# A change to a kernel

A Trainium2 kernel in Tile for eight cores. Each change is traced through the code before it is run; then its result is given, and at the end why.

## The inputs

From the reference program:

~~~python
D_MODEL = 2048
BATCH = 1
SEQ = 256
DEPTH = 2
Q_BLOCK = 128
HALF_WIDTH = D_MODEL // 2
HEAD_DIM_SB = 128
N_HEADS_SB = HALF_WIDTH // HEAD_DIM_SB
N_HEADS_DSA = 16
HEAD_DIM_DSA = HALF_WIDTH // N_HEADS_DSA
N_HEADS_IDX = 8
HEAD_DIM_IDX = 64
TOPK_MAX = 256
N_HEADS_DIL = 16
HEAD_DIM_DIL = D_MODEL // N_HEADS_DIL
DILATED_CONFIGS = ((128, 1), (512, 4), (2048, 16))
N_BUCKETS = 32
BUCKET_MAX_DIST = 2048
N_BIAS_HEADS = 16
D_FF = 4 * D_MODEL
N_EVEN = (DEPTH + 1) // 2
N_ODD = DEPTH // 2
DN_ALPHA = (2 * DEPTH) ** 0.25
DN_BETA = (8 * DEPTH) ** -0.25
LN_EPS = 1e-5
NEG = -1e30
EVEN_WIDTHS = (HALF_WIDTH, HALF_WIDTH, HALF_WIDTH,
               HALF_WIDTH, HALF_WIDTH, HALF_WIDTH,
               N_HEADS_IDX * HEAD_DIM_IDX, HEAD_DIM_IDX,
               N_HEADS_IDX)
EVEN_IN = sum(EVEN_WIDTHS)
ODD_IN = 3 * N_HEADS_DIL * HEAD_DIM_DIL
kernel_name = 'hybrid_stickbreak_dsa_dilated_deepnorm'
_drawn_inputs = setup_float32
def setup_float32(seed: int = 0) -> dict:
    key = jax.random.key(0)
    ks = jax.random.split(key, 12)
    f32 = jnp.float32
    even_scale = np.concatenate([
        np.ones(2 * HALF_WIDTH), np.full(HALF_WIDTH, DN_BETA),
        np.ones(2 * HALF_WIDTH), np.full(HALF_WIDTH, DN_BETA),
        np.ones(N_HEADS_IDX * HEAD_DIM_IDX + HEAD_DIM_IDX + N_HEADS_IDX)]).astype(np.float32)
    odd_scale = np.concatenate([np.ones(2 * D_MODEL), np.full(D_MODEL, DN_BETA)]).astype(np.float32)
    x = jax.random.normal(ks[0], (BATCH, SEQ, D_MODEL), f32)
    even_w_in = jax.random.normal(ks[1], (N_EVEN, D_MODEL, EVEN_IN), f32) * (D_MODEL ** -0.5) * jnp.asarray(even_scale)
    even_w_out = jax.random.normal(ks[2], (N_EVEN, 2 * HALF_WIDTH, D_MODEL), f32) * ((2 * HALF_WIDTH) ** -0.5 * DN_BETA)
    odd_w_in = jax.random.normal(ks[3], (N_ODD, D_MODEL, ODD_IN), f32) * (D_MODEL ** -0.5) * jnp.asarray(odd_scale)
    odd_w_out = jax.random.normal(ks[4], (N_ODD, D_MODEL, D_MODEL), f32) * (D_MODEL ** -0.5 * DN_BETA)
    rel_bias = jax.random.normal(ks[5], (N_BUCKETS, N_BIAS_HEADS), f32) * 0.5
    ln_mix_g = 1.0 + 0.05 * jax.random.normal(ks[6], (DEPTH, D_MODEL), f32)
    ln_mix_b = 0.02 * jax.random.normal(ks[7], (DEPTH, D_MODEL), f32)
    ffn_w1 = jax.random.normal(ks[8], (DEPTH, D_MODEL, D_FF), f32) * (D_MODEL ** -0.5 * DN_BETA)
    ffn_w2 = jax.random.normal(ks[9], (DEPTH, D_FF, D_MODEL), f32) * (D_FF ** -0.5 * DN_BETA)
    ln_ffn_g = 1.0 + 0.05 * jax.random.normal(ks[10], (DEPTH, D_MODEL), f32)
    ln_ffn_b = 0.02 * jax.random.normal(ks[11], (DEPTH, D_MODEL), f32)
    return {'x': x, 'even_w_in': even_w_in, 'even_w_out': even_w_out,
            'odd_w_in': odd_w_in, 'odd_w_out': odd_w_out, 'rel_bias': rel_bias,
            'ln_mix_g': ln_mix_g, 'ln_mix_b': ln_mix_b, 'ffn_w1': ffn_w1, 'ffn_w2': ffn_w2,
            'ln_ffn_g': ln_ffn_g, 'ln_ffn_b': ln_ffn_b}
def setup_float32(seed=0):
    import zlib
    import numpy as np
    out = dict(_drawn_inputs(seed))
    spreads = {}
    factors = {'rel_bias': 2.79}
    for name, (base, spread) in spreads.items():
        noise = np.random.default_rng([zlib.crc32(name.encode()), seed]).standard_normal(out[name].shape)
        drawn = base * np.exp(spread * noise) if base else spread * noise
        out[name] = __import__('jax').numpy.asarray(drawn.astype(out[name].dtype))
    for name, factor in factors.items():
        out[name] = (out[name] * factor).astype(out[name].dtype)
    return out
def setup_inputs():
    return {k: jnp.asarray(v).astype(jnp.bfloat16) for k, v in setup_float32(0).items()}
~~~

## The kernel

This version passes the check below.

~~~python
import math
import ml_dtypes
import numpy as np
import concourse.bass as bass
from concourse import mybir
BF = mybir.dt.bfloat16
F32 = mybir.dt.float32
ALU = mybir.AluOpType
ACT = mybir.ActivationFunctionType
AX = mybir.AxisListType
GROUPS = [list(range(8))]
ALL8 = ("core_a", "core_b", "hbm")
NEG = -1e30
TAKEN = -3e38
ALPHA = 4.0 ** 0.25
EPS = 1e-5
def input_shard_spec():
    return {
        "ffn_w1": (None, None, ALL8),
        "ffn_w2": (None, ALL8, None),
        "odd_w_out": (None, ALL8, None),
    }
def _bucket(dist):
    d_f = np.maximum(dist, 1).astype(np.float32)
    large = 16 + (np.log(d_f / np.float32(16)) / np.float32(math.log(2048 / 16)) * np.float32(16)).astype(np.int32)
    large = np.minimum(large, 31)
    return np.where(dist < 16, dist, large)
def _constants():
    i = np.arange(128)
    s, t = i[:, None], i[None, :]
    c = np.arange(256)[None, :]
    b = np.zeros((128, 1056), np.float32)
    b[:, 0:128] = np.eye(128)
    b[:, 128:256] = np.eye(128)[::-1]
    b[:, 256:272] = (s % 16) == np.arange(16)[None, :]
    b[:, 272:400] = np.where(s >= t, NEG, 0.0)
    b[:, 400:528] = np.where(s >= t, -1.0, 0.0)
    b[:, 528:784] = np.where(c > 128 + s, NEG, 0.0)
    b[:, 784:912] = np.where(s // 8 == t // 8, 1.0 / 2048, 0.0)
    b[:, 912:1056] = np.arange(144)[None, :] == 8 * (s % 16) + 7
    m = np.arange(384)
    d = 255 - m
    onehot = (_bucket(np.maximum(d, 0))[None, :] == np.arange(32)[:, None]).astype(np.float32)
    count = (d <= 128).astype(np.float64) + (d % 4 == 0) + (d % 16 == 0)
    lncount = np.where((d >= 0) & (count > 0), np.log(np.maximum(count, 1)), NEG)
    rows = np.zeros((2, 768), np.float32)
    rows[:, 0:384] = np.where(d >= 0, 0.0, NEG)
    rows[:, 384:768] = lncount
    return b.astype(ml_dtypes.bfloat16), onehot.astype(ml_dtypes.bfloat16), rows
def kernel(tc, ins, outs):
    nc = tc.nc
    out = outs[0]
    V, S, T, G, D = nc.vector, nc.scalar, nc.tensor, nc.gpsimd, nc.sync
    cb, coh, crows = _constants()
    cb_d = nc.inline_tensor(cb, name="cb")
    coh_d = nc.inline_tensor(coh, name="coh")
    crows_d = nc.inline_tensor(crows, name="crows")
    rvec_d = nc.dram_tensor("rvec", [3, 2, 384], BF)
    pid = D.partition_id()
    vpid = V.partition_id()
    S.preload_act_table_set("natural_log_exp_and_others")
    import contextlib
    with contextlib.ExitStack() as es:
        const = es.enter_context(tc.sbuf_pool(name="const", bufs=1))
        wp = es.enter_context(tc.sbuf_pool(name="wp", bufs=1))
        act = es.enter_context(tc.sbuf_pool(name="act", bufs=1))
        pmm = es.enter_context(tc.psum_pool(name="pmm", bufs=3))
        pat = es.enter_context(tc.psum_pool(name="pat", bufs=3))
        psm = es.enter_context(tc.psum_pool(name="psm", bufs=2))
        wdmas = []
        last_pe, after = [None], [None]
        SYNC = mybir.DependencyInfo(mybir.DependencyClass.Sync, mybir.DependencyReason.DATA)
        def wload(dst, src, depth=3):
            i = D.dma_start(out=dst, in_=src)
            if len(wdmas) >= depth:
                tc.add_manual_dep(i.ins, wdmas[-depth].ins.name, SYNC, reason="keep the DMA queues short")
            for gate in (last_pe[0], after[0]):
                if gate is not None:
                    tc.add_manual_dep(i.ins, gate.ins.name, SYNC, reason="load between exchanges")
            wdmas.append(i)
            return i
        def MM(*args, **kw):
            last_pe[0] = T.matmul(*args, **kw)
        def T_(shape, dt, name, bufs=None, tag=None):
            return act.tile(shape, dt, name=name, tag=tag or name, bufs=bufs)
        cbt = const.tile([128, 272], BF, name="cbt")
        S.dma_start(out=cbt[:], in_=cb_d[:, 0:272])
        ident, anti, sel = cbt[:, 0:128], cbt[:, 128:256], cbt[:, 256:272]
        xin = wp.tile([128, 2, 2048], BF, name="xin", tag="big", bufs=10)
        for h in range(2):
            for q in range(2):
                D.dma_start(out=xin[:, h, q * 1024:(q + 1) * 1024],
                            in_=ins["x"][0, h * 128:(h + 1) * 128, q * 1024:(q + 1) * 1024])
        win = ins["even_w_in"][0]
        wI = wp.tile([128, 16, 136], BF, name="wI")
        wD = wp.tile([128, 16, 384], BF, name="wD", tag="wq", bufs=2)
        wB = wp.tile([128, 16, 384], BF, name="wB", tag="wq", bufs=2)
        def cols(src, start, n, k0, k1):
            return src[k0 * 128:k1 * 128, bass.ds(start, n)].rearrange("(a p) f -> p a f", p=128)
        wload(wI[:, :, 0:64], cols(win, 6144 + pid * 64, 64, 0, 16))
        wload(wI[:, :, 64:136], win[:, 6656:6728].rearrange("(a p) f -> p a f", p=128))
        oht = const.tile([32, 384], BF, name="oht")
        S.dma_start(out=oht[:], in_=coh_d[:, :])
        rowst = const.tile([2, 768], F32, name="rowst")
        S.dma_start(out=rowst[:], in_=crows_d[:, :])
        relt = const.tile([32, 2], BF, name="relt")
        D.dma_start(out=relt[:], in_=ins["rel_bias"][:, bass.ds(pid * 2, 2)])
        cct = const.tile([128, 784], BF, name="cct")
        D.dma_start(out=cct[:], in_=cb_d[:, 272:1056])
        negm, causal = cct[:, 0:128], cct[:, 256:512]
        gbt = const.tile([128, 128], BF, name="gbt")
        for j, n in enumerate(("ln_mix_g", "ln_mix_b", "ln_ffn_g", "ln_ffn_b")):
            G.dma_start(out=gbt[j * 32:(j + 1) * 32, :], in_=ins[n][:, :].rearrange("l (k p) -> (l k) p", p=128))
        ones = const.tile([128, 128], F32, name="ones")
        negO = const.tile([128, 128], F32, name="negO")
        negL = const.tile([128, 128], F32, name="negL")
        same = const.tile([128, 128], F32, name="same")
        alphaI = const.tile([128, 128], F32, name="alphaI")
        G.tensor_copy(same[:], cct[:, 512:640])
        G.tensor_scalar(out=alphaI[:], in0=ident, scalar1=ALPHA, scalar2=None, op0=ALU.mult)
        place = cct[:, 640:784]
        gbrow = const.tile([128, 2, 256], BF, name="gbrow")
        G.memset(ones[:], 1.0 / 2048)
        G.memset(negO[:], -1.0)
        G.tensor_copy(negL[:], cct[:, 128:256])
        ones, negO, negL = ones[:], negO[:], negL[:]
        for base, w in ((0, wB), (3072, wD)):
            for j in range(3):
                for q in range(2):
                    wload(w[:, q * 8:q * 8 + 8, j * 128:(j + 1) * 128],
                          cols(win, base + 1024 * j + pid * 128, 128, q * 8, q * 8 + 8))
        wout0 = ins["even_w_out"][0]
        wO0 = wp.tile([128, 2, 2048], BF, name="wO0")
        wload(wO0[:, 0, :], wout0[bass.ds(pid * 128, 128), :])
        wload(wO0[:, 1, :], wout0[bass.ds(pid * 128 + 1024, 128), :])
        W = {}
        pending = []
        def queue_ffn(l):
            w1, w2 = ins["ffn_w1"][l], ins["ffn_w2"][l]
            for q in range(4):
                for e in range(2):
                    def emit(q=q, e=e):
                        if e == 0:
                            W[f"w1{l}", q] = wp.tile([128, 16, 256], BF, name=f"w1_{l}_{q}", tag="big", bufs=10)
                        wload(W[f"w1{l}", q][:, e * 8:e * 8 + 8, :],
                              w1[e * 1024:e * 1024 + 1024, q * 256:q * 256 + 256].rearrange("(a p) f -> p a f", p=128), 2)
                    pending.append((f"w1{l}", emit))
            for q in range(4):
                for e in range(2):
                    def emit(q=q, e=e):
                        if e == 0:
                            W[f"w2{l}", q] = wp.tile([128, 8, 512], BF, name=f"w2_{l}_{q}", tag="big", bufs=10)
                        wload(W[f"w2{l}", q][:, e * 4:e * 4 + 4, :],
                              w2[e * 512:e * 512 + 512, q * 512:q * 512 + 512].rearrange("(a p) f -> p a f", p=128), 2)
                    pending.append((f"w2{l}", emit))
        queue_ffn(0)
        win1 = ins["odd_w_in"][0]
        for q in range(2):
            for j in range(3):
                def emit(q=q, j=j):
                    if j == 0:
                        W["in1", q] = wp.tile([128, 8, 768], BF, name=f"wI1{q}", tag="wq", bufs=2)
                    wload(W["in1", q][:, :, j * 256:(j + 1) * 256], cols(win1, j * 2048 + pid * 256, 256, q * 8, q * 8 + 8), 2)
                pending.append(("in1", emit))
        for e in range(2):
            def emit(e=e):
                if e == 0:
                    W["out1"] = wp.tile([128, 2, 2048], BF, name="wO1")
                wload(W["out1"][:, e, :], ins["odd_w_out"][0][e * 128:(e + 1) * 128, :], 2)
            pending.append(("out1", emit))
        queue_ffn(1)
        hold = set()
        dma_clock = [30000]
        def emit_weight(n=1):
            for _ in range(n):
                if pending and (n == 1 or not hold):
                    pending.pop(0)[1]()
        def need(key):
            while any(k == key for k, _ in pending):
                emit_weight()
        def pump(clock):
            while pending and not hold and dma_clock[0] <= clock + 1700:
                emit_weight()
                dma_clock[0] = max(dma_clock[0], clock) + 1650
        eps = const.tile([128, 1], F32, name="eps")
        V.memset(eps[:], EPS)
        gb = const.tile([128, 128], F32, name="gb")
        hank = const.tile([128, 2, 3, 256], BF, name="hank")
        def ln_gb(which, l):
            o = (0 if which == "mix" else 64) + l * 16
            return gb[:, o:o + 16], gb[:, o + 32:o + 48]
        def tables():
            gbp = psm.tile([128, 128], BF, name="gbp", tag="sm")
            T.transpose(gbp[:], gbt[:], ident)
            S.activation(gb[:], gbp[:], ACT.Copy)
            rp = psm.tile([2, 384], F32, name="rp", tag="sm")
            MM(rp[:], relt[:], oht[:], start=True, stop=True)
            rf = T_([2, 384], F32, "rf", tag="hrelu", bufs=2)
            rv = T_([2, 3, 384], BF, "rv", tag="hrelu", bufs=2)
            V.tensor_tensor(out=rv[:, 0, :], in0=rp[:], in1=rowst[:, 0:384], op=ALU.add)
            V.tensor_tensor(out=rf[:], in0=rp[:], in1=rowst[:, 384:768], op=ALU.add)
            V.tensor_copy(rv[:, 1, :], rf[:])
            V.tensor_tensor(out=rv[:, 2, :], in0=rf[:], in1=rv[:, 1, :], op=ALU.subtract)
            G.dma_start(out=rvec_d[:, :, :].rearrange("c h m -> h c m"), in_=rv[:])
            hankel(0)
        def hankel(c):
            for j in range(2):
                row = rvec_d[c, j:j + 1, 0:256]
                i = (D if c else G).dma_start(out=hank[:, j, c, :], in_=bass.AP(row.tensor, row.offset, [[1, 128], [1, 256]]))
                if c:
                    tc.add_manual_dep(i.ins, last_pe[0].ins.name, SYNC, reason="after the first attention")
        idle = const.tile([128, 512], BF, name="idle")
        V.memset(idle[:], 0.0)
        def warm(n):
            ps = psm.tile([128, 512], F32, name="warm", tag="sm")
            for _ in range(n):
                T.matmul(ps[:], idle[:, 0:128], idle[:], start=True, stop=True)
        xT = [None, None]
        xres = [None, None]
        def fm(ps, xs, w):
            for k in range(16):
                MM(ps, w(k), xs(k), start=(k == 0), stop=(k == 15))
        def tm(ps, xs, w):
            for k in range(16):
                MM(ps, xs(k), w(k), start=(k == 0), stop=(k == 15))
        def mm_tile(shape):
            return pmm.tile(shape, F32, name="mm", tag="mm")
        def gather(dst, src, pattern, h):
            with tc.collective(replica_groups=GROUPS, shared_outs=[dst], sems=1, stream=f"s{h}") as cc:
                (r,) = cc.sems
                n = cc.remote_dma_broadcast_einops(dst, src, remote_sem=r, repeat=pattern)
                cc.wait_inc(r, n, acquire=[dst])
        PASS = 66
        QUARTERS = [(0, 512), (512, 512), (1024, 512), (1536, 512)]
        def scatter(h, tile_of, hold_at, pieces=QUARTERS, evac="act"):
            recv, parts = [], []
            for n, (c, w) in enumerate(pieces):
                if n == hold_at:
                    hold.add(h)
                recv.append(T_([128, w], BF, f"recv{h}{n}", tag=f"recv{h}{c // 512}{c % 512}"))
                part = T_([128, w], BF, f"part{h}", bufs=4) if w == 512 else T_([128, w], BF, f"tail{h}", tag="m_tail", bufs=2)
                ps = yield from tile_of(n, c, w)
                if evac == "dve":
                    last = V.tensor_copy(part[:], ps[:])
                else:
                    last = S.activation(part[:], ps[:], ACT.Copy)
                parts.append(part)
            with tc.collective(replica_groups=GROUPS, shared_outs=[r[:] for r in recv], sems=len(pieces), stream=f"s{h}") as cc:
                for q, r in enumerate(recv):
                    n = cc.remote_dma_broadcast_einops(r[:], parts[q][:], remote_sem=cc.sems[q], rearrange="R (S a) f -> S (R a) f")
                    cc.wait_inc(cc.sems[q], n, acquire=[r[:]])
            return recv, last
        def exchange_ln(h, which, l, tile_of, hold_at):
            recv, last = yield from scatter(h, tile_of, hold_at)
            if (which, l, h) == ("mix", 0, 1):
                warm(10)
            hold.discard(h)
            after[0] = last
            emit_weight(3 if (which, l, h) == ("mix", 0, 0) else 4)
            hold.add(h)
            yield 0, (3000 if which == "ffn" else 3900 if (l, h) != (0, 1) else 4400), 0
            ps = psm.tile([128, 16, 16], F32, name="lnps", tag="sm")
            for k in range(16):
                MM(ps[:, k, :], recv[k // 4][:, (k % 4) * 128:(k % 4 + 1) * 128], sel, start=True, stop=True)
            xp = T_([128, 16, 16], F32, f"xp{h}")
            st = T_([128, 32], F32, f"st{h}")
            sq = T_([128, 16, 16], F32, "sq", bufs=1)
            with tc.high_priority():
                V.scalar_tensor_tensor(out=xp[:], in0=xres[h][:], scalar=ALPHA, in1=ps[:].rearrange("p k a -> p a k"), op0=ALU.mult, op1=ALU.add)
                V.tensor_reduce(out=st[:, 0:16], in_=xp[:], axis=AX.X, op=ALU.add)
                S.activation(sq[:], xp[:], ACT.Square)
                V.tensor_reduce(out=st[:, 16:32], in_=sq[:], axis=AX.X, op=ALU.add)
            yield 400, 1900, 0
            sp = psm.tile([128, 32], F32, name="stps", tag="sm")
            MM(sp[:], ones, st[:], start=True, stop=True)
            mv = T_([128, 48], F32, f"mv{h}")
            g, b = ln_gb(which, l)
            xb = T_([128, 16, 16], BF, f"xb{h}")
            with tc.high_priority():
                S.activation(mv[:, 32:48], sp[:, 0:16], ACT.Square)
                V.tensor_copy(mv[:, 0:16], sp[:, 0:16])
                V.tensor_tensor(out=mv[:, 16:32], in0=sp[:, 16:32], in1=mv[:, 32:48], op=ALU.subtract)
                S.activation(mv[:, 32:48], mv[:, 16:32], ACT.Ln, bias=eps[:])
                S.activation(mv[:, 32:48], mv[:, 32:48], ACT.Exp, scale=-0.5)
                V.tensor_tensor(out=xp[:], in0=xp[:], in1=mv[:, 0:16].unsqueeze(2).to_broadcast([128, 16, 16]), op=ALU.subtract)
                V.tensor_tensor(out=xp[:], in0=xp[:], in1=g.unsqueeze(1).to_broadcast([128, 16, 16]), op=ALU.mult)
                V.tensor_tensor(out=xp[:], in0=xp[:], in1=mv[:, 32:48].unsqueeze(2).to_broadcast([128, 16, 16]), op=ALU.mult)
                after[0] = V.tensor_tensor(out=xb[:], in0=xp[:], in1=b.unsqueeze(1).to_broadcast([128, 16, 16]), op=ALU.add)
            done.add(f"ln{h}")
            r = T_([128, 16, 16], F32, f"xres{h}", bufs=2)
            G.tensor_tensor(out=r[:], in0=xp[:], in1=b.unsqueeze(1).to_broadcast([128, 16, 16]), op=ALU.add)
            xres[h] = r
            full = T_([128, 8, 256], BF, f"xfull{h}")
            gather(full[:], xb[:].rearrange("p a k -> p (a k)"), "R p f -> S p R f", h)
            v = full[:].rearrange("p r (a k) -> p (r a) k", k=16)
            xT[h] = lambda k: v[:, :, k]
            hold.discard(h)
            yield 100, 5000, 1
        def finish_ln(h, tile_of):
            rows = xres[h][:].rearrange("p a (g e) -> p e (a g)", e=2)
            pieces = QUARTERS[:3] + [(1536, 256), (1792, 256)]
            recv, _ = yield from scatter(h, tile_of, None, pieces)
            ps = psm.tile([128, 256], F32, name="fin", tag="sm")
            for e in range(2):
                MM(ps[:, e * 128:(e + 1) * 128], rows[:, e, :], alphaI[:], start=(e == 0), stop=False)
            yield 530, 2500, 0
            for g in range(8):
                q = min(g // 2, 3) if g < 7 else 4
                o = g * 256 - pieces[q][0]
                MM(ps[:], place[:, 7 - g:135 - g], recv[q][:, o:o + 256], start=False, stop=(g == 7))
            st = T_([128, 2], F32, f"fst{h}")
            sq = T_([128, 256], F32, "sq", bufs=1)
            with tc.high_priority():
                V.tensor_reduce(out=st[:, 0:1], in_=ps[:], axis=AX.X, op=ALU.add)
                S.activation(sq[:], ps[:], ACT.Square, accum_out=st[:, 1:2])
            yield 1056, 900, 0
            sp = psm.tile([128, 2], F32, name="fstp", tag="sm")
            MM(sp[:], same[:], st[:], start=True, stop=True)
            mv = T_([128, 4], F32, f"fmv{h}")
            t = T_([128, 256], F32, f"xp{h}")
            o = T_([128, 256], BF, f"xb{h}")
            with tc.high_priority():
                V.tensor_copy(mv[:, 0:2], sp[:])
                V.scalar_tensor_tensor(out=mv[:, 2:3], in0=mv[:, 0:1], scalar=mv[:, 0:1], in1=mv[:, 1:2], op0=ALU.mult, op1=ALU.subtract)
                S.activation(mv[:, 3:4], mv[:, 2:3], ACT.Ln, scale=-1.0, bias=eps[:])
                S.activation(mv[:, 3:4], mv[:, 3:4], ACT.Exp, scale=-0.5)
                V.scalar_tensor_tensor(out=t[:], in0=ps[:], scalar=mv[:, 0:1], in1=gbrow[:, 0, :], op0=ALU.subtract, op1=ALU.mult)
                V.scalar_tensor_tensor(out=o[:], in0=t[:], scalar=mv[:, 3:4], in1=gbrow[:, 1, :], op0=ALU.mult, op1=ALU.add)
            full = T_([128, 8, 256], BF, f"xfull{h}")
            dst = out[0, h * 128:(h + 1) * 128, :].rearrange("(r a) (g c) -> (a g) r c", r=8, g=8)
            with tc.collective(replica_groups=GROUPS, shared_outs=[full[0:64], full[64:128]], sems=2, stream=f"s{h}") as cc:
                for q in range(2):
                    p = slice(q * 64, q * 64 + 64)
                    n = cc.remote_dma_broadcast_einops(full[p], o[p, :], remote_sem=cc.sems[q], repeat="R p f -> S p R f")
                    cc.wait_inc(cc.sems[q], n, acquire=[full[p]])
            for q in range(2):
                D.dma_start(out=dst[q * 64:q * 64 + 64], in_=full[q * 64:q * 64 + 64])
            yield 100, 0, 0
        def late_tables():
            hankel(1)
            hankel(2)
            for n, name in enumerate(("ln_ffn_g", "ln_ffn_b")):
                row = ins[name][1:2, 0:256]
                i = D.dma_start(out=gbrow[:, n, :], in_=bass.AP(row.tensor, row.offset, [[0, 16], [256, 8], [1, 256]]))
                tc.add_manual_dep(i.ins, last_pe[0].ins.name, SYNC, reason="after the first attention")
        def out_tiles(oTs, w, after_ln=False):
            def tile_of(n, c, width):
                if n == 0 and after_ln:
                    yield from wait_for("ln0")
                for i in range(n, 3 if n == 0 else n + 1):
                    if i not in held:
                        held[i] = mm_tile([128, 512])
                        MM(held[i][:], oTs[0], w[:, 0, i * 512:(i + 1) * 512], start=True, stop=False)
                MM(held[n][:], oTs[1], w[:, 1, c:c + 512], start=False, stop=True)
                yield 530, 0, 0
                return held[n]
            held = {}
            return tile_of
        def ffn(h, l):
            need(f"w1{l}")
            if (h, l) == (0, 0):
                late_tables()
            hT = T_([128, 8, 128], BF, f"hT{h}")
            for g in range(2):
                ps = mm_tile([128, 4, 128])
                for j in range(4):
                    m = g * 4 + j
                    fm(ps[:, j, :], xT[h], lambda k: W[f"w1{l}", m // 2][:, k, (m % 2) * 128:(m % 2 + 1) * 128])
                    if j < 3:
                        yield 16 * PASS, 0, 3
                r = T_([128, 4, 128], F32, "hrelu", bufs=2)
                S.activation(r[:], ps[:], ACT.Relu)
                V.tensor_tensor(out=hT[:, g * 4:g * 4 + 4, :], in0=r[:], in1=r[:], op=ALU.mult)
                yield 16 * PASS, (0 if g == 0 else 1300), 3
            need(f"w2{l}")
            prio = -1 if (h, l) == (1, 0) else 3
            held = {}
            def part_tile(n, c, width, k0):
                if n not in held:
                    held[n] = mm_tile([128, width])
                for k in range(k0, k0 + 4):
                    MM(held[n][:], hT[:, k, :], W[f"w2{l}", c // 512][:, k, c % 512:c % 512 + width], start=(k == 0), stop=(k == 7))
                yield width // 32 * PASS, 0, prio
            def tile_of(n, c, width):
                if n != 1:
                    yield from part_tile(n, c, width, 0)
                if n == 0:
                    yield from part_tile(1, 512, 512, 0)
                yield from part_tile(n, c, width, 4)
                return held[n]
            if l == 0:
                yield from exchange_ln(h, "ffn", 0, tile_of, 2)
            else:
                yield from finish_ln(h, tile_of)
        def softmax(lg, w):
            nm = T_([128, 1], F32, "nm", bufs=4)
            V.tensor_reduce(out=nm[:], in_=lg, axis=AX.X, op=ALU.max, negate=True)
            p = T_([128, 256], BF, "pexp", bufs=3)
            sm = T_([128, 1], F32, "sm", bufs=4)
            S.activation(p[:, :w], lg, ACT.Exp, bias=nm[:], accum_out=sm[:])
            rs = T_([128, 1], F32, "rs", bufs=4)
            V.reciprocal(rs[:], sm[:])
            pn = T_([128, 256], BF, "pn", bufs=4)
            V.tensor_scalar(out=pn[:, :w], in0=p[:, :w], scalar1=rs[:], scalar2=None, op0=ALU.mult)
            return pn
        def ptrans(pn, nb):
            tp = pat.tile([128, 2, 128], BF, name="ptp", tag="at")
            for b in range(nb):
                T.transpose(tp[:, b, :], pn[:, b * 128:(b + 1) * 128], ident)
            pT = T_([128, 2, 128], BF, "pT", bufs=4)
            V.tensor_copy(pT[:, :nb, :], tp[:, :nb, :])
            return pT
        kiT = T_([128, 256], BF, "kiT")
        qiT = [T_([64, 128], BF, f"qiT{h}") for h in range(2)]
        qiG = [T_([128, 8, 128], BF, f"qiG{h}", tag=f"hT{h}") for h in range(2)]
        wiT = T_([128, 2, 8], F32, "wiT")
        qd = [[T_([128, 128], BF, f"qd{h}{j}") for j in range(2)] for h in range(2)]
        kd = T_([128, 256], BF, "kd")
        vd = [T_([128, 2, 128], BF, f"vd{h}") for h in range(2)]
        qs = [T_([128, 128], BF, f"qs{h}") for h in range(2)]
        ks = T_([128, 256], BF, "ks")
        vs = T_([128, 2, 128], BF, "vs")
        for h in range(2):
            G.memset(vd[h][:], 0.0)
            for j in range(2):
                G.memset(qd[h][j][:], 0.0)
        mk = [None, None]
        accs = [None, None]
        oTs = [None, None]
        oTd = [None, None]
        done = set()
        def xprep(h):
            t = T_([128, 16, 128], BF, f"xT0_{h}", tag=f"xfull{h}")
            for g in range(4):
                ps = pat.tile([128, 4, 128], BF, name="xtp", tag="at")
                for j in range(4):
                    k = g * 4 + j
                    T.transpose(ps[:, j, :], xin[:, h, k * 128:(k + 1) * 128], ident)
                if g % 2 == 0:
                    V.tensor_copy(t[:, g * 4:g * 4 + 4, :], ps[:])
                else:
                    S.activation(t[:, g * 4:g * 4 + 4, :], ps[:], ACT.Copy)
            r = T_([128, 16, 16], F32, f"xres{h}", bufs=2)
            V.tensor_copy(r[:], t[:, :, bass.ds(vpid * 16, 16)].rearrange("p k a -> p a k"))
            xT[h] = lambda k: t[:, k, :]
            xres[h] = r
            yield 1712, 0, 0
        def idx_proj(h):
            ps = mm_tile([128, 128])
            fm(ps[:], xT[h], lambda k: wI[:, k, 0:128])
            V.tensor_copy(qiT[h][:], ps[0:64, :])
            S.activation(kiT[64:128, h * 128:(h + 1) * 128], ps[64:128, :], ACT.Copy)
            gather(qiG[h][64:128], qiT[h][:], "R p f -> S p R f", h)
            ps = mm_tile([128, 8])
            tm(ps[:], xT[h], lambda k: wI[:, k, 128:136])
            V.tensor_copy(wiT[:, h, :], ps[:])
            yield 2000, 0, 0
        def score(h):
            w = 128 * (h + 1)
            c0 = 128 * (1 - h)
            acc = T_([128, 256], F32, f"acc{h}", tag=f"xp{h}")
            per = 512 // w
            for g in range(8 // per):
                ps = pat.tile([128, 512], F32, name="sc", tag="at")
                for j in range(per):
                    MM(ps[:, j * w:(j + 1) * w], qiG[h][64:128, g * per + j, :], kiT[64:128, 0:w], start=True, stop=True)
                r = T_([128, 512], F32, "screlu", bufs=2)
                S.activation(r[:], ps[:], ACT.Relu)
                for j in range(per):
                    hd = g * per + j
                    V.scalar_tensor_tensor(out=acc[:, :w], in0=r[:, j * w:(j + 1) * w], scalar=wiT[:, h, hd:hd + 1],
                                           in1=(causal[:, c0:256] if hd == 0 else acc[:, :w]), op0=ALU.mult, op1=ALU.add)
                yield 4 * 107, 500, 0
            accs[h] = acc
            if h == 0:
                topk(0)
        def topk(h):
            w = 128 * (h + 1)
            acc = accs[h]
            for it in range(8):
                m8 = T_([128, 8], F32, "m8", bufs=2)
                V.max(out=m8[:], in_=acc[:, :w])
                V.match_replace(out=acc[:, :w], in_to_replace=m8[:], in_values=acc[:, :w], imm_value=TAKEN)
            m = T_([128, 256], BF, f"mk{h}")
            V.tensor_scalar(out=m[:, :w], in0=acc[:, :w], scalar1=-2e38, scalar2=NEG, op0=ALU.is_gt, op1=ALU.mult)
            mk[h] = m
        def proj3(w, evac_qk, evac_v, name):
            ps = {}
            def part(h, j):
                if j == 0:
                    ps[h] = mm_tile([128, 256])
                if j < 2:
                    fm(ps[h][:, j * 128:(j + 1) * 128], xT[h], lambda k: w[:, k, j * 128:(j + 1) * 128])
                if j == 1:
                    evac_qk(h, ps[h])
                    done.add(f"{name}k{h}")
                if j == 2:
                    pv = mm_tile([128, 128])
                    tm(pv[:], xT[h], lambda k: w[:, k, 256:384])
                    evac_v(h, pv)
                    done.add(f"{name}v{h}")
            return part
        def dsa_evac_qk(h, ps):
            for j in range(2):
                S.activation(qd[h][j][64 * j:64 * j + 64, :], ps[64 * j:64 * j + 64, 0:128], ACT.Copy, scale=0.125)
            S.activation(kd[:, h * 128:(h + 1) * 128], ps[:, 128:256], ACT.Copy)
        def dsa_evac_v(h, ps):
            for j in range(2):
                S.activation(vd[j][:, h, 64 * j:64 * j + 64], ps[:, 64 * j:64 * j + 64], ACT.Copy)
        def sb_evac_qk(h, ps):
            S.activation(qs[h][:], ps[:, 0:128], ACT.Copy, scale=128 ** -0.5)
            S.activation(ks[:, h * 128:(h + 1) * 128], ps[:, 128:256], ACT.Copy)
        def sb_evac_v(h, ps):
            S.activation(vs[:, h, :], ps[:], ACT.Copy)
        dsa_part = proj3(wD, dsa_evac_qk, dsa_evac_v, "dsa")
        sb_part = proj3(wB, sb_evac_qk, sb_evac_v, "sb")
        def dsa_attn(h):
            w = 128 * (h + 1)
            c0 = 128 * (1 - h)
            pns = []
            for j in range(2):
                ps = pat.tile([128, 256], F32, name="lg", tag="at")
                MM(ps[:, :w], qd[h][j][:], kd[:, :w], start=True, stop=False)
                MM(ps[:, :w], anti, hank[:, j, 0, c0:256], start=False, stop=False)
                MM(ps[:, :w], ident, mk[h][:, :w], start=False, stop=True)
                pns.append(softmax(ps[:, :w], w))
            yield 6 * 107, 2000, 0
            hold.add(h)
            pTs = []
            for j in range(2):
                pTs.append(ptrans(pns[j], h + 1))
            yield 200, (0 if h == 0 else 600), 0
            yield from wait_for(f"dsav{h}", "dsav0")
            po = pat.tile([128, 128], F32, name="po", tag="at")
            n = 0
            for j in range(2):
                for b in range(h + 1):
                    MM(po[:], vd[j][:, b, :], pTs[j][:, b, :], start=(n == 0), stop=(n == 2 * h + 1))
                    n += 1
            oT = T_([128, 128], BF, f"oTd{h}")
            S.activation(oT[:], po[:], ACT.Copy)
            oTd[h] = oT
            yield 200, 500, 0
            done.add(f"da{h}")
        def sb_attn(h):
            nb = h + 1
            ps = pat.tile([128, 2, 128], F32, name="sbz", tag="at")
            for b in range(nb):
                MM(ps[:, b, :], ks[:, b * 128:(b + 1) * 128], qs[h][:], start=True, stop=(b != h))
                if b == h:
                    MM(ps[:, b, :], ident, negm, start=False, stop=True)
            u = T_([128, 2, 128], F32, "sbu", bufs=2)
            sp = T_([128, 2, 128], F32, "sbsp", bufs=2)
            S.activation(u[:, :nb, :], ps[:, :nb, :], ACT.Abs)
            S.activation(u[:, :nb, :], u[:, :nb, :], ACT.Exp, scale=-1.0)
            S.activation(u[:, :nb, :], u[:, :nb, :], ACT.Ln, bias=1.0)
            V.scalar_tensor_tensor(out=sp[:, :nb, :], in0=ps[:, :nb, :], scalar=0.0, in1=u[:, :nb, :], op0=ALU.max, op1=ALU.add)
            yield 107 * nb, 2300, 0
            p2 = pat.tile([128, 2, 128], F32, name="sbl", tag="at")
            for b in range(nb):
                MM(p2[:, b, :], ks[:, b * 128:(b + 1) * 128], qs[h][:], start=True, stop=False)
                if b == h:
                    MM(p2[:, b, :], ident, negm, start=False, stop=False)
                else:
                    MM(p2[:, b, :], negO, sp[:, 1, :], start=False, stop=False)
                MM(p2[:, b, :], negL, sp[:, b, :], start=False, stop=True)
            a = T_([128, 2, 128], BF, "sba", bufs=2)
            S.activation(a[:, :nb, :], p2[:, :nb, :], ACT.Exp)
            yield 500 * nb, 600, 0
            yield from wait_for(f"sbv{h}", "sbv0")
            po = pat.tile([128, 128], F32, name="po", tag="at")
            for b in range(nb):
                MM(po[:], vs[:, b, :], a[:, b, :], start=(b == 0), stop=(b == nb - 1))
            oT = T_([128, 128], BF, f"oTs{h}")
            V.tensor_copy(oT[:], po[:])
            oTs[h] = oT
            yield 107 * nb, 500, 0
            done.add(f"sa{h}")
        k1 = T_([128, 2, 256], BF, "k1")
        v1 = T_([128, 2, 256], BF, "v1")
        def layer1_mix(h):
            w = 128 * (h + 1)
            c0 = 128 * (1 - h)
            need("out1")
            wI1 = [W["in1", q] for q in range(2)]
            q1 = T_([128, 2, 128], BF, f"q1_{h}")
            pns = []
            def proj(ps, c):
                fm(ps, xT[h], lambda k: wI1[k // 8][:, k % 8, c:c + 128])
            def logits(j):
                ps = pat.tile([128, 256], F32, name="lg", tag="at")
                MM(ps[:, :w], q1[:, j, :], k1[:, j, :w], start=True, stop=False)
                MM(ps[:, :w], anti, hank[:, j, 1, c0:256], start=False, stop=False)
                MM(ps[:, :w], anti, hank[:, j, 2, c0:256], start=False, stop=True)
                pns.append(softmax(ps[:, :w], w))
            for j in range(2):
                ps = mm_tile([128, 2, 128])
                proj(ps[:, 0, :], j * 128)
                yield 1056, 0, 1
                if j == 1:
                    logits(0)
                proj(ps[:, 1, :], 256 + j * 128)
                V.tensor_scalar(out=q1[:, j, :], in0=ps[:, 0, :], scalar1=128 ** -0.5, scalar2=None, op0=ALU.mult)
                S.activation(k1[:, j, h * 128:(h + 1) * 128], ps[:, 1, :], ACT.Copy)
                yield 1056 + j * 200, 0, 1
            hold.add(h)
            ps = mm_tile([128, 256])
            for k in range(16):
                MM(ps[:], xT[h](k), wI1[k // 8][:, k % 8, 512:768], start=(k == 0), stop=(k == 15))
                if k == 4:
                    logits(1)
                if k in (4, 9):
                    yield 700, 0, 1
            S.activation(v1[:, h, :], ps[:], ACT.Copy)
            done.add(f"v1{h}")
            yield 700, 500, 0
            pTs = []
            for j in range(2):
                pTs.append(ptrans(pns[j], h + 1))
            yield 200, 600, 0
            oT1 = []
            hold.add(h)
            for j in range(2):
                po = pat.tile([128, 128], F32, name="po", tag="at")
                for b in range(h + 1):
                    MM(po[:], v1[:, b, j * 128:(j + 1) * 128], pTs[j][:, b, :], start=(b == 0), stop=(b == h))
                oT = T_([128, 128], BF, f"oT1{h}{j}")
                S.activation(oT[:], po[:], ACT.Copy)
                oT1.append(oT[:])
                yield 66 * (h + 1), (0 if j == 0 else 500), 0
            yield from exchange_ln(h, "mix", 1, out_tiles(oT1, W["out1"]), 0)
        now = [0]
        def until(t):
            yield 0, max(0, t - now[0]), 0
        def wait_for(*names):
            while not all(n in done for n in names):
                yield None
        def projections(h):
            arrive = 9300
            for part in (sb_part, dsa_part):
                for j in range(3):
                    arrive += 3000
                    if (h, j) == (0, 0) and part is sb_part:
                        continue
                    yield from until(arrive)
                    part(h, j)
                    yield 1056, 0, 0
        def score_thread(h):
            yield from until(15500)
            yield from score(h)
        def sb_thread(h):
            yield from wait_for(f"sbk{h}", "sbk0")
            yield 0, 700, 0
            yield from sb_attn(h)
        def dsa_thread(h):
            yield from wait_for(f"dsak{h}", "dsak0")
            if h == 1:
                yield from wait_for("da0")
                topk(1)
                yield from until(33500)
            yield 0, 700, 0
            yield from dsa_attn(h)
        def main_thread(h):
            yield from wait_for(f"da{h}", f"sa{h}")
            hold.add(h)
            if h == 0:
                emit_weight()
            yield from exchange_ln(h, "mix", 0, out_tiles((oTs[h][:], oTd[h][:]), wO0, h == 1), 0)
            yield from ffn(h, 0)
            if h == 1:
                yield from wait_for("v10")
            yield from layer1_mix(h)
            yield from ffn(h, 1)
        def run(gens, clock=0):
            live = [[0, 0, n, g] for n, g in enumerate(gens)]
            while live:
                now[0] = clock
                ready = [t for t in live if t[0] <= clock]
                moved = False
                for t in sorted(ready, key=lambda t: (t[1], t[2])):
                    try:
                        got = next(t[3])
                    except StopIteration:
                        live.remove(t)
                        moved = True
                        break
                    if got is None:
                        continue
                    dur, delay, t[1] = got
                    clock += dur
                    t[0] = clock + delay
                    moved = True
                    break
                if not moved:
                    later = [t[0] for t in live if t[0] > clock]
                    assert later, "no thread can go on"
                    clock = min(later)
                pump(clock)
            return clock
        def flat(gen):
            for _ in gen:
                pass
        with tc.manual_schedule(engines={mybir.EngineType.PE}):
            warm(6)
            flat(xprep(0))
            flat(xprep(1))
            warm(9)
            flat(idx_proj(0))
            flat(idx_proj(1))
            tables()
            sb_part(0, 0)
            flat(score(0))
            run([score_thread(1), dsa_thread(0), sb_thread(0), main_thread(0), projections(0),
                 sb_thread(1), dsa_thread(1), main_thread(1), projections(1)], 14200)
~~~

## The check

Each version is built for the chip and then run in the instruction-level simulator with its race detector on. The run must end, and the outputs must be finite and agree with the reference within bounds. A version can fail by a data race, a semaphore race, a deadlock, NaN or inf, wrong values, a read of memory that it has not written, or a refusal by the build. The simulator fills memory that was never written with NaN and refuses most reads of bytes that still belong to an earlier tile. Tile gives a tile its slot at its first write; tiles of one tag take their slots in the order in which the code first writes them, while other ready work may be reordered; a deadlock over slots is found when the kernel is built.

## Change 1, to the kernel above

~~~diff
--- before.py
+++ after.py
@@ -143,16 +143,16 @@
                         if e == 0:
                             W[f"w1{l}", q] = wp.tile([128, 16, 256], BF, name=f"w1_{l}_{q}", tag="big", bufs=10)
                         wload(W[f"w1{l}", q][:, e * 8:e * 8 + 8, :],
-                              w1[e * 1024:e * 1024 + 1024, q * 256:q * 256 + 256].rearrange("(a p) f -> p a f", p=128), 2)
-                    pending.append((f"w1{l}", emit))
+                              w1[e * 1024:e * 1024 + 1024, q * 256:q * 256 + 256].rearrange("(a p) f -> p a f", p=128))
+                    pending.append((f"w1{l}", q, emit))
             for q in range(4):
                 for e in range(2):
                     def emit(q=q, e=e):
                         if e == 0:
                             W[f"w2{l}", q] = wp.tile([128, 8, 512], BF, name=f"w2_{l}_{q}", tag="big", bufs=10)
                         wload(W[f"w2{l}", q][:, e * 4:e * 4 + 4, :],
-                              w2[e * 512:e * 512 + 512, q * 512:q * 512 + 512].rearrange("(a p) f -> p a f", p=128), 2)
-                    pending.append((f"w2{l}", emit))
+                              w2[e * 512:e * 512 + 512, q * 512:q * 512 + 512].rearrange("(a p) f -> p a f", p=128))
+                    pending.append((f"w2{l}", q, emit))
         queue_ffn(0)
         win1 = ins["odd_w_in"][0]
         for q in range(2):
@@ -160,28 +160,41 @@
                 def emit(q=q, j=j):
                     if j == 0:
                         W["in1", q] = wp.tile([128, 8, 768], BF, name=f"wI1{q}", tag="wq", bufs=2)
-                    wload(W["in1", q][:, :, j * 256:(j + 1) * 256], cols(win1, j * 2048 + pid * 256, 256, q * 8, q * 8 + 8), 2)
-                pending.append(("in1", emit))
+                    wload(W["in1", q][:, :, j * 256:(j + 1) * 256], cols(win1, j * 2048 + pid * 256, 256, q * 8, q * 8 + 8))
+                pending.append(("in1", q, emit))
         for e in range(2):
             def emit(e=e):
                 if e == 0:
                     W["out1"] = wp.tile([128, 2, 2048], BF, name="wO1")
-                wload(W["out1"][:, e, :], ins["odd_w_out"][0][e * 128:(e + 1) * 128, :], 2)
-            pending.append(("out1", emit))
+                wload(W["out1"][:, e, :], ins["odd_w_out"][0][e * 128:(e + 1) * 128, :])
+            pending.append(("out1", e, emit))
         queue_ffn(1)
         hold = set()
         dma_clock = [30000]
+        now = [0]
+        arrival = {}
+        def emit_one():
+            key, q, emit = pending.pop(0)
+            emit()
+            dma_clock[0] = max(dma_clock[0], now[0]) + 1590
+            arrival[key, q] = dma_clock[0] + 1500
         def emit_weight(n=1):
             for _ in range(n):
                 if pending and (n == 1 or not hold):
-                    pending.pop(0)[1]()
+                    emit_one()
         def need(key):
-            while any(k == key for k, _ in pending):
-                emit_weight()
-        def pump(clock):
-            while pending and not hold and dma_clock[0] <= clock + 1700:
-                emit_weight()
-                dma_clock[0] = max(dma_clock[0], clock) + 1650
+            while any(k == key for k, _, _ in pending):
+                emit_one()
+        def pump():
+            while pending and not hold and dma_clock[0] <= now[0] + 1700:
+                emit_one()
+        def until(t, prio=0):
+            if t > now[0]:
+                yield 0, t - now[0], prio
+        def loaded(key, q, prio):
+            while (key, q) not in arrival or any((k, p) == (key, q) for k, p, _ in pending):
+                yield None
+            yield from until(arrival[key, q], prio)
         eps = const.tile([128, 1], F32, name="eps")
         V.memset(eps[:], EPS)
         gb = const.tile([128, 128], F32, name="gb")
@@ -255,6 +268,7 @@
             if (which, l, h) == ("mix", 0, 1):
                 warm(10)
             hold.discard(h)
+            dma_clock[0] = max(dma_clock[0], now[0]) + 1460
             after[0] = last
             emit_weight(3 if (which, l, h) == ("mix", 0, 0) else 4)
             hold.add(h)
@@ -295,6 +309,7 @@
             v = full[:].rearrange("p r (a k) -> p (r a) k", k=16)
             xT[h] = lambda k: v[:, :, k]
             hold.discard(h)
+            dma_clock[0] = max(dma_clock[0], now[0] + 3000) + 1460
             yield 100, 5000, 1
         def finish_ln(h, tile_of):
             rows = xres[h][:].rearrange("p a (g e) -> p e (a g)", e=2)
@@ -357,7 +372,6 @@
             held = {}
             return tile_of
         def ffn(h, l):
-            need(f"w1{l}")
             if (h, l) == (0, 0):
                 late_tables()
             hT = T_([128, 8, 128], BF, f"hT{h}")
@@ -365,6 +379,8 @@
                 ps = mm_tile([128, 4, 128])
                 for j in range(4):
                     m = g * 4 + j
+                    if m % 2 == 0:
+                        yield from loaded(f"w1{l}", m // 2, 3)
                     fm(ps[:, j, :], xT[h], lambda k: W[f"w1{l}", m // 2][:, k, (m % 2) * 128:(m % 2 + 1) * 128])
                     if j < 3:
                         yield 16 * PASS, 0, 3
@@ -372,10 +388,10 @@
                 S.activation(r[:], ps[:], ACT.Relu)
                 V.tensor_tensor(out=hT[:, g * 4:g * 4 + 4, :], in0=r[:], in1=r[:], op=ALU.mult)
                 yield 16 * PASS, (0 if g == 0 else 1300), 3
-            need(f"w2{l}")
             prio = -1 if (h, l) == (1, 0) else 3
             held = {}
             def part_tile(n, c, width, k0):
+                yield from loaded(f"w2{l}", c // 512, prio)
                 if n not in held:
                     held[n] = mm_tile([128, width])
                 for k in range(k0, k0 + 4):
@@ -629,9 +645,6 @@
                 oT1.append(oT[:])
                 yield 66 * (h + 1), (0 if j == 0 else 500), 0
             yield from exchange_ln(h, "mix", 1, out_tiles(oT1, W["out1"]), 0)
-        now = [0]
-        def until(t):
-            yield 0, max(0, t - now[0]), 0
         def wait_for(*names):
             while not all(n in done for n in names):
                 yield None
@@ -693,9 +706,13 @@
                     break
                 if not moved:
                     later = [t[0] for t in live if t[0] > clock]
-                    assert later, "no thread can go on"
-                    clock = min(later)
-                pump(clock)
+                    if later:
+                        clock = min(later)
+                    else:
+                        assert pending, "no thread can go on"
+                        emit_one()
+                now[0] = clock
+                pump()
             return clock
         def flat(gen):
             for _ in gen:
~~~

### Trace

1. The hunks, in order.
   - `queue_ffn`, in1 and out1 entries: `wload` depth goes 2→3, and pending tuples gain `q` (or `e`). Tags `big` (10 slots) and `wq` (2 slots).
   - `now`, `arrival`, `emit_one`, `until` and `loaded` are defined early; `pump` and `need` are rewritten.
   - `exchange_ln`: two `dma_clock` bumps.
   - `ffn`: `need(w1)` and `need(w2)` go; `loaded` precedes each even `m` and each `part_tile`.
   - The old `now`/`until` go.
   - `run`: with no thread able to go on it emits a weight load instead of asserting.

2. Are the new names sound? Every append has three fields, `emit_one` unpacks three, and `need` and `loaded` iterate three. `now` is one list, written at the top and bottom of `run`'s loop. `until` now yields nothing if the time has passed; its callers use `yield from`, so that is legal.

3. Can a weight tile be read before its load is written in the program? For w1, `m` = 0, 2, 4, 6 calls `loaded` with q = 0..3, and odd `m` uses the same q. For w2, the piece at c=1792 gives `c // 512` = 3. `arrival` is set after the first half-load (e=0), but the loop also requires `not any((k, p) == (key, q) for k, p, _ in pending)`, so e=1 must be emitted too. Layer 1 mixing still calls `need("out1")`, and in1 lies before out1 in the list. That condition closes the question for both halves; the hardware wait is Tile's own dependency.

4. Can `loaded` spin for ever? It yields None while its load is pending, and `hold` can block `pump`. If all threads are idle, `later` is empty and `emit_one()` runs, ignoring `hold`. Each such pass shortens `pending`, so the generator run ends.

5. Depth 3 loosens a queue-length limit only: `tc.add_manual_dep(i.ins, wdmas[-depth].ins.name, ...)` still names an earlier DMA, and the two gates name earlier instructions. No data ordering rested on it, since destinations are separate tiles or separate parts of one.

6. `big`: 10 slots of 8 KiB per partition. xin, four w1_0 and four w2_0 make 9; w1_1_0 takes the tenth, w1_1_1 xin's, and w1_1_2 that of w1_0_0. A later load may be written before ffn(1,0)'s last reads; it then waits for them, and those reads need only earlier loads. The list order is unchanged, so no cycle arises. in1 reuses the wB and wD slots, whose readers are the early projections.

7. PSUM slots are the sharper place. PE is under `manual_schedule`, so PE order is written order. Tag `mm` has three slots, and `out_tiles` at n=0 opens three before closing any. If another thread then has a half-filled `mm` tile, the third first write waits for a tile whose closing matmul is behind it: deadlock. So does the new timing put an open tile there? The simulated clock must be run.

8. Layer 0, thread 0 (µs): `da0` ≈ 29.6, out tiles end ≈ 31.7, the exchange adds 3.9 and the statistics about 2.3, so `ln0` and its gather come at ≈ 38.0 and ffn(0,0) at ≈ 43.1. Thread 1: `da1` ≈ 38.4, out tiles 38.4–40.6 at priority 0. No ffn tile is open then; `loaded` can only move ffn(0,0) later. Its gather is ≈ 47.3 and ffn(1,0) starts ≈ 52.4.

9. Loads: 5 halves of w1_0 are emitted by the end of thread 0's out tiles (one by `pump`, one in `main_thread`, three in `exchange_ln`), and 4 loads at the end of thread 1's: the other 3 halves and the first of w2_0. The clock after the bumps is ≈ 45.0, so q2 arrives ≈ 48.1 and q3 ≈ 51.3. Thread 0 ends w1 near 53.9. The rest of w2_0 follows after the 47.3 gather: arrivals ≈ 56.4, 59.6, 62.8 and 66.0. `hold.add(0)` at n=2 falls after the last of these has been emitted, or else step 4's path emits it.

10. During a wait at m=2 or 6 one `mm` tile stays open. During w2 thread 0 waits for q1 with only `held[0]` open, because `loaded` precedes `mm_tile`. Thread 1 meanwhile has one w1 tile: two in all. At q1, thread 0 opens `held[1]` (three) and, at equal priority 3, wins by its lower index until both close. Thread 1's priority -1 w2 part starts only after its w1, at about 70.

11. Thread 0 ends w2 at T0 ≈ 68. Thread 1 still has roughly 2.6 of w1, 1.3 delay and 8.4 of w2, so T1 ≈ T0+12.5. Thread 0 yields to priority -1 until T0+12.5. On this hand estimate `v10` is set about 6 later, and its `out_tiles` start ≈ T0+21. Thread 1 can enter layer 1 only at T1+10.3 ≈ T0+22.8. The `out_tiles` yields are `530, 0, 0`, and priority 0 beats thread 1's priority 1, so they run unbroken. The margin is near 1.6: thin, and the estimate is by hand, but the order holds.

12. Thread 1's layer 1 projections then run about T0+23 to T0+32, and its `out_tiles` to ≈ T0+34. ffn(0,1) starts near T0+34.6, and a load wait only delays it. In the last ffn both threads have priority 3, and thread 0 leads by index. It may hold two tiles while thread 1 holds one: three slots. From n=2 on, each piece is opened after its `loaded` and closed by its own second part.

13. Did removing `need(w1)` move anything that late tables rely on? `late_tables` still follows a matmul and uses `last_pe[0]`. hank 1 and 2 and gbrow are first read in layer 1 and in `finish_ln`, after those writes in the text.

14. Collectives, semaphores and streams are not edited. Each thread uses its own stream, and the order of collectives within each stream is unchanged. Matmul start flags and arithmetic are untouched; interleaved groups lie in separate PSUM tiles, and the Trainium skill's page on PSUM limits the `first_mm` clearing to its own bank and quadrants.

15. Weighing: no missing load, no undefined name, no changed value. The riskiest new access is the `mm` tile left open across `loaded`, against the three tiles of `out_tiles`; placing `yield from loaded(...)` before `held[n] = mm_tile(...)`, together with the priorities, closes it on the hand-run clock. A slot deadlock is the chief remaining risk, since that clock was only estimated. The forecast is that the version passes.

Verdict before the run: it passes the check (chance of passing: 74 in 100).

### Result

The version deadlocked.

~~~text
concourse.bass_interp.DeadlockException: Deadlock detected!
Tile mm_1691 (needed by I-1692, InstMatmult from kernel.py::83) is waiting for a slot of tag 'mm' (without tag= or offset=, a tile's tag is its name) of pool 'pmm' (bufs=3); all of that tag's slots are held by mm_1668, mm_1687, mm_1689.
If the tiles on a line above must be live at the same time, raise bufs= for their tag or give some of them another tag.
Core 0, ins I-1693, InstMatmult from kernel.py::83 deadlocked waiting for instruction I-1692, InstMatmult from kernel.py::83 to start in instruction I-1693
Core 0, ins I-1694, InstActivation from kernel.py::259 deadlocked waiting for instruction I-1693, InstMatmult from kernel.py::83 to complete in instruction I-1694
Core 0, ins I-1697, InstMatmult from kernel.py::83 deadlocked waiting for instruction I-1693, InstMatmult from kernel.py::83 to start in instruction I-1697
Core 0, ins I-1698, InstActivation from kernel.py::259 deadlocked waiting for instruction I-1697, InstMatmult from kernel.py::83 to complete in instruction I-1698
Core 0, ins I-1698, InstActivation from kernel.py::259 deadlocked waiting for instruction I-1694, InstActivation from kernel.py::259 to start in instruction I-1698
Core 0, ins I-1702, InstActivation from kernel.py::259 deadlocked waiting for instruction I-1698, InstActivation from kernel.py::259 to start in instruction I-1702
Core 0, ins I-1706, InstMatmult from kernel.py::83 deadlocked waiting for instruction I-1692, InstMatmult fro
~~~

## Trying a fix

The message says mm_1691 has no slot: mm_1668, mm_1687 and mm_1689 hold all three. I-1692, I-1693 and the evacuation I-1694 match `out_tiles` at n=0: mm_1687, mm_1689 and mm_1691 are its three tiles, opened before I-1693 closes the first. Between mm_1668 and mm_1687 there is room for 16 matmuls, a recv and a part tile, so mm_1668 is likely the other thread's half-filled projection or w1 tile; its closing matmuls come later on PE. The message is cut. Step 7 named this hazard; steps 8 to 12 excused it by clock. The `loaded` waits and clock bumps moved the threads. A repair can bound open `mm` tiles by count, at `out_tiles` and `part_tile`. The two slots of `sm` have the same slip in `finish_ln`: two `fin` tiles would block `stps`/`fstp`.

~~~diff
--- before.py
+++ after.py
@@ -237,4 +237,8 @@
             for k in range(16):
                 MM(ps, xs(k), w(k), start=(k == 0), stop=(k == 15))
+        mm_open = [0]
+        def mm_room(n):
+            while mm_open[0] + n > 3:
+                yield None
         def mm_tile(shape):
             return pmm.tile(shape, F32, name="mm", tag="mm")
@@ -316,4 +320,6 @@
             pieces = QUARTERS[:3] + [(1536, 256), (1792, 256)]
             recv, _ = yield from scatter(h, tile_of, None, pieces)
+            if h == 1:
+                yield from wait_for("fin0")
             ps = psm.tile([128, 256], F32, name="fin", tag="sm")
             for e in range(2):
@@ -343,4 +349,5 @@
                 V.scalar_tensor_tensor(out=o[:], in0=t[:], scalar=mv[:, 3:4], in1=gbrow[:, 1, :], op0=ALU.mult, op1=ALU.add)
             full = T_([128, 8, 256], BF, f"xfull{h}")
+            done.add(f"fin{h}")
             dst = out[0, h * 128:(h + 1) * 128, :].rearrange("(r a) (g c) -> (a g) r c", r=8, g=8)
             with tc.collective(replica_groups=GROUPS, shared_outs=[full[0:64], full[64:128]], sems=2, stream=f"s{h}") as cc:
@@ -363,9 +370,13 @@
                 if n == 0 and after_ln:
                     yield from wait_for("ln0")
+                if n == 0:
+                    yield from mm_room(3)
                 for i in range(n, 3 if n == 0 else n + 1):
                     if i not in held:
                         held[i] = mm_tile([128, 512])
+                        mm_open[0] += 1
                         MM(held[i][:], oTs[0], w[:, 0, i * 512:(i + 1) * 512], start=True, stop=False)
                 MM(held[n][:], oTs[1], w[:, 1, c:c + 512], start=False, stop=True)
+                mm_open[0] -= 1
                 yield 530, 0, 0
                 return held[n]
@@ -378,4 +389,5 @@
             for g in range(2):
                 ps = mm_tile([128, 4, 128])
+                mm_open[0] += 1
                 for j in range(4):
                     m = g * 4 + j
@@ -385,4 +397,5 @@
                     if j < 3:
                         yield 16 * PASS, 0, 3
+                mm_open[0] -= 1
                 r = T_([128, 4, 128], F32, "hrelu", bufs=2)
                 S.activation(r[:], ps[:], ACT.Relu)
@@ -394,7 +407,11 @@
                 yield from loaded(f"w2{l}", c // 512, prio)
                 if n not in held:
+                    yield from mm_room(1)
                     held[n] = mm_tile([128, width])
+                    mm_open[0] += 1
                 for k in range(k0, k0 + 4):
                     MM(held[n][:], hT[:, k, :], W[f"w2{l}", c // 512][:, k, c % 512:c % 512 + width], start=(k == 0), stop=(k == 7))
+                if k0 == 4:
+                    mm_open[0] -= 1
                 yield width // 32 * PASS, 0, prio
             def tile_of(n, c, width):
@@ -612,4 +629,5 @@
             for j in range(2):
                 ps = mm_tile([128, 2, 128])
+                mm_open[0] += 1
                 proj(ps[:, 0, :], j * 128)
                 yield 1056, 0, 1
@@ -617,4 +635,5 @@
                     logits(0)
                 proj(ps[:, 1, :], 256 + j * 128)
+                mm_open[0] -= 1
                 V.tensor_scalar(out=q1[:, j, :], in0=ps[:, 0, :], scalar1=128 ** -0.5, scalar2=None, op0=ALU.mult)
                 S.activation(k1[:, j, h * 128:(h + 1) * 128], ps[:, 1, :], ACT.Copy)
@@ -622,4 +641,5 @@
             hold.add(h)
             ps = mm_tile([128, 256])
+            mm_open[0] += 1
             for k in range(16):
                 MM(ps[:], xT[h](k), wI1[k // 8][:, k % 8, 512:768], start=(k == 0), stop=(k == 15))
@@ -628,4 +648,5 @@
                 if k in (4, 9):
                     yield 700, 0, 1
+            mm_open[0] -= 1
             S.activation(v1[:, h, :], ps[:], ACT.Copy)
             done.add(f"v1{h}")
~~~

`out_tiles` now starts only with no counted tile open, and a w2 tile only with a slot free. Elsewhere one thread holds at most two and the other one, so three slots suffice. No circular wait arises: whoever holds the two tiles a waiter needs wants no third. The early projection tiles stay uncounted, but close before `da0`. `fin1` waits for `fin0`. The chief risk is a different interleaving that exposes a weight-slot or DMA-order fault hidden behind this deadlock. Chance of passing: 80 in 100.

The patched version passed the check.

The run confirms that the counted bounds clear the deadlock in the check; the patched version was not run on a chip. It cures the fault and keeps the change; the price is that `out_tiles` waits for three free slots. Which tile mm_1668 was stays a guess. "close before `da0`" is so by clock only for thread 1's projections: `proj3`'s `ps[1]` is uncounted and nothing orders it before thread 0's `out_tiles`, the place left to mend. Two `fin` tiles would block `fstp`, not "`stps`/`fstp`"; no run tested that wait alone.

## Why change 1 failed

The rule comes from the message and from `tc.manual_schedule`: a first write beyond a tag's slots waits, and PE runs in written order, so a closing matmul written behind that write can never free a slot. In the passing kernel the same lines open three tiles at once. Only its generator timing kept a half-filled foreign tile away from them.

On a chip. The build stops while the instructions are being ordered, so no program exists and nothing reaches a chip.

The trace in hindsight. Step 7 asked the right question; step 11 or step 12 (the printed message names neither the thread nor the layer of the `out_tiles`) and step 15 closed it wrongly. Step 11 claimed that the `out_tiles` yields "run unbroken" because "priority 0 beats thread 1's priority 1". That bears on the time after `out_tiles` has begun. It does not show that no foreign tile is open when it begins, because priority ranks only threads that are ready. Before layer 1's `out_tiles`, thread 0 or 1 sleeps in `yield 66 * (h + 1), (0 if j == 0 else 500), 0`, and a thread of priority 1 or 3 may open a tile and yield with it half-filled. `run`'s filter `t[0] <= clock` showed this.

The rest was a hand clock with margins of 1.6 (step 11) and 0.6 (step 12, T0+34 against T0+34.6), too thin for an estimate of that kind. The patched version asks for room by count instead, with `yield from mm_room(3)`.

Step 15 also named the wrong exposure, a tile left open across `loaded`. The foreign tile likely stayed open across an ordinary yield. Placing `loaded` before `held[n] = mm_tile(...)` guards each new w2 tile across its own load only, not the `ps` of w1.

To carry over. When a change retimes generators that share a PSUM tag under a manual PE order, count for each place that opens all the slots whether another generator can be suspended there with a half-filled tile; a sleep before that place defeats priority, and a hand-estimated margin does not close the question.
